# A change to a kernel

A Trainium2 kernel in Tile for eight cores. Each change is traced through the code before it is run; then its result is given, and at the end why.

## The inputs

From the reference program:

~~~python
D_MODEL = 1024
BATCH = 1
SEQ = 512
DEPTH = 2
HEAD_DIM = 128
RET_HEADS = 4
MOBA_HEADS = 4
FOX_HEADS = 8
RET_WIDTH = RET_HEADS * HEAD_DIM
MOBA_WIDTH = MOBA_HEADS * HEAD_DIM
FOX_WIDTH = FOX_HEADS * HEAD_DIM
RET_CHUNK = 128
MOBA_BLOCK = 256
MOBA_TOPK = 3
MOBA_Q_CHUNK = 32
FOX_Q_BLOCK = 128
N_REL_BUCKETS = 32
REL_MAX_DISTANCE = 128
ROPE_BASE = 10000.0
RMS_EPS = 1e-6
GN_EPS = 1e-5
NEG = -1e30
FFN_HIDDEN = ((8 * D_MODEL + 3 * 256 - 1) // (3 * 256)) * 256
N_EVEN = (DEPTH + 1) // 2
N_ODD = DEPTH // 2
EVEN_IN = 4 * RET_WIDTH + 3 * MOBA_WIDTH
ODD_IN = 3 * FOX_WIDTH + FOX_HEADS
kernel_name = "hybrid_retention_moba_fox_block"
_drawn_inputs = setup_float32
def setup_float32(seed: int = 0) -> dict:
    key = jax.random.key(0)
    ks = jax.random.split(key, 15)
    f32 = jnp.float32
    def w(k, shape, fan_in):
        return jax.random.normal(k, shape, f32) * (fan_in ** -0.5)
    def gain(k, shape):
        return 1.0 + 0.05 * jax.random.normal(k, shape, f32)
    return {
        "x": jax.random.normal(ks[0], (BATCH, SEQ, D_MODEL), f32),
        "rel_bias": 0.5 * jax.random.normal(ks[1], (N_REL_BUCKETS, MOBA_HEADS), f32),
        "norm_mix_pre": gain(ks[2], (DEPTH, D_MODEL)),
        "norm_mix_post": gain(ks[3], (DEPTH, D_MODEL)),
        "norm_ffn_pre": gain(ks[4], (DEPTH, D_MODEL)),
        "norm_ffn_post": gain(ks[5], (DEPTH, D_MODEL)),
        "even_w_in": w(ks[6], (N_EVEN, D_MODEL, EVEN_IN), D_MODEL),
        "even_gn": gain(ks[7], (N_EVEN, RET_WIDTH)),
        "even_w_out": w(ks[8], (N_EVEN, RET_WIDTH + MOBA_WIDTH, D_MODEL), RET_WIDTH + MOBA_WIDTH),
        "odd_w_in": w(ks[9], (N_ODD, D_MODEL, ODD_IN), D_MODEL),
        "odd_b_forget": 2.0 + 0.5 * jax.random.normal(ks[10], (N_ODD, FOX_HEADS), f32),
        "odd_w_out": w(ks[11], (N_ODD, FOX_WIDTH, D_MODEL), FOX_WIDTH),
        "ffn_w_in": w(ks[12], (DEPTH, D_MODEL, 2 * FFN_HIDDEN), D_MODEL),
        "ffn_w_out": w(ks[13], (DEPTH, FFN_HIDDEN, D_MODEL), FFN_HIDDEN),
    }
def setup_float32(seed=0):
    import zlib
    import numpy as np
    out = dict(_drawn_inputs(seed))
    spreads = {}
    factors = {}
    for name, (base, spread) in spreads.items():
        noise = np.random.default_rng([zlib.crc32(name.encode()), seed]).standard_normal(out[name].shape)
        drawn = base * np.exp(spread * noise) if base else spread * noise
        out[name] = __import__('jax').numpy.asarray(drawn.astype(out[name].dtype))
    for name, factor in factors.items():
        out[name] = (out[name] * factor).astype(out[name].dtype)
    return out
def setup_inputs():
    return {k: jnp.asarray(v).astype(jnp.bfloat16) for k, v in setup_float32(0).items()}
~~~

## The kernel

This version passes the check below.

~~~python
import math
import ml_dtypes
import numpy as np
from concourse import mybir
import concourse.bass as bass
BF = mybir.dt.bfloat16
F32 = mybir.dt.float32
ACT = mybir.ActivationFunctionType
ALU = mybir.AluOpType
AX = mybir.AxisListType
JA, JB, JC, JD = 4, 5, 8, 6
GROUPS = [list(range(8))]
S, D, HD = 512, 1024, 128
FF, FC = 2816, 352
CH = [(0, 128), (128, 128), (256, 96)]
NEG = -1e30
def input_shard_spec():
    return {}
def _consts():
    bf = ml_dtypes.bfloat16
    ident = np.eye(128)
    perm = np.zeros((128, 128))
    perm[np.arange(128), (np.arange(128) + 64) % 128] = 1.0
    exch = np.eye(128)[::-1]
    i = np.arange(128)
    mask = np.where(i[None, :] <= i[:, None], 0.0, -NEG)
    inv = np.power(10000.0, -np.arange(0, HD, 2, dtype=np.float32) / HD).astype(np.float32)
    ang = np.arange(S, dtype=np.float32)[None, :] * inv[:, None]
    cos = np.concatenate([np.cos(ang), np.cos(ang)], 0)
    sin = np.concatenate([-np.sin(ang), np.sin(ang)], 0)
    packed = np.concatenate([perm, exch, mask, cos, sin], 1).astype(bf)
    log_g = np.log1p(-np.power(2.0, -5.0 - np.arange(4)))
    diff = np.arange(S)[None, :] - i[:, None]
    dec = np.where(diff >= 0, np.exp(log_g[:, None, None] * np.maximum(diff, 0)), 0.0)
    rel = 511 - np.arange(640)
    n = np.maximum(rel, 0)
    nf = np.maximum(n, 1).astype(np.float32)
    large = 16 + (np.log(nf / np.float32(16)) / np.float32(math.log(8)) * 16).astype(np.int32)
    bucket = np.where(n < 16, n, np.minimum(large, 31))
    onehot = (bucket[None, :] == np.arange(32)[:, None]).astype(bf)
    tri = (i[:, None] <= i[None, :]).astype(np.float32)
    return ident.astype(bf), packed, dec.astype(bf), onehot, tri
def kernel(tc, ins, outs):
    nc = tc.nc
    out = outs[0]
    ident_d, packed_d, dec_d, onehot_d, tri_d = (
        nc.inline_tensor(a, name=n) for a, n in zip(_consts(), ("c_ident", "c_packed", "c_dec", "c_onehot", "c_tri")))
    E = mybir.EngineType
    SYNC = mybir.DependencyInfo(mybir.DependencyClass.Sync, mybir.DependencyReason.DATA)
    NLE = "natural_log_exp_and_others"
    with tc.manual_schedule(engines={E.Activation, E.PE, E.SP, E.DVE}), tc.sbuf_pool(name="sb", bufs=1) as pool, \
            tc.sbuf_pool(name="wk", bufs=2) as wk, tc.psum_pool(name="ps", bufs=1) as psum:
        def T(shape, dt, name, tag=None):
            return pool.tile(shape, dt, name=name, tag=tag or name)
        def B(i, shape=(128, S), dt=F32):
            return psum.tile(list(shape), dt, name=f"bank{i}", tag=f"bank{i}")
        xr = [T([128, D], BF, f"xr{t}") for t in range(4)]
        g0row = T([16, 128], BF, "g0row")
        nc.scalar.dma_start(out=g0row[:], in_=ins["norm_mix_pre"].rearrange("l (k p) -> (l k) p", p=128))
        ident = T([128, 128], BF, "ident")
        nc.scalar.dma_start(out=ident[:], in_=ident_d[:])
        for t in range(4):
            nc.sync.dma_start(out=xr[t][:], in_=ins["x"][0, t * 128:(t + 1) * 128, :])
        hp = T([32, 4], BF, "hp")
        nc.sync.dma_start(out=hp[:], in_=ins["rel_bias"][:, :])
        onehot = T([32, 640], BF, "onehot")
        nc.sync.dma_start(out=onehot[:], in_=onehot_d[:])
        nc.scalar.preload_act_table_set(NLE)
        ones = T([128, 128], BF, "ones")
        nc.gpsimd.memset(ones[:], 1.0 / D)
        eps = T([128, 2], F32, "eps")
        nc.gpsimd.memset(eps[:, 0:1], 1e-6)
        nc.gpsimd.memset(eps[:, 1:2], 1e-5)
        jsrc = T([128, S], BF, "jsrc")
        nc.vector.memset(jsrc[:], 0.5)
        def junk(bank, n):
            for _ in range(n):
                nc.tensor.matmul(bank[:], lhsT=ones[:], rhs=jsrc[:], start=True, stop=True)
        pid = nc.partition_id()
        ew = [T([128, 8, 128], BF, f"ew{g}") for g in range(4)]
        w_e = ins["even_w_in"][0].rearrange("(k p) c -> p k c", p=128)
        for g in (2, 0, 1, 3):
            off = pid * 128 + 1536 if g == 3 else pid * 128 + (pid // 4) * 1536 + g * 512
            nc.sync.dma_start(out=ew[g][:], in_=w_e[:, :, bass.ds(off, 128)])
        packed = T([128, 3 * 128 + 2 * 512], BF, "packed")
        nc.sync.dma_start(out=packed[:], in_=packed_d[:])
        perm, exch, mask = packed[:, 0:128], packed[:, 128:256], packed[:, 256:384]
        cosT, sinT = packed[:, 384:896], packed[:, 896:1408]
        dec = T([128, S], BF, "dec")
        nc.sync.dma_start(out=dec[:], in_=dec_d[bass.ds(pid % 4, 1)].rearrange("o p c -> p (o c)"))
        gn = T([128, 1], BF, "gn")
        nc.sync.dma_start(out=gn[:], in_=ins["even_gn"][0, bass.ds((pid % 4) * 128, 128)].rearrange("(p o) -> p o", o=1))
        wi = [T([128, 8, 2, FC], BF, "wi0", "wi"), None]
        wfa = T([128, 8, 2, D], BF, "wfa")
        wfb = T([96, 8, D], BF, "wfb")
        owv = T([128, 8, 129], BF, "owv")
        ow = []
        def issue(loads, n, after=None):
            for _ in range(min(n, len(loads))):
                o, i = loads.pop(0)
                d = nc.sync.dma_start(out=o, in_=i)
                if after is not None:
                    tc.add_manual_dep(d.ins, after.ins.name, SYNC, reason="load window")
        def loads_wo(dst, src):
            v = src.rearrange("(k p) c -> p k c", p=128)
            return [(dst[:, j, :], v[:, j, :]) for j in range(8)]
        def loads_wi(l):
            if l:
                wi[1] = T([128, 8, 2, FC], BF, "wi1", "wi")
            v = ins["ffn_w_in"][l].rearrange("(k p) c -> p k c", p=128)
            return [(wi[l][:, 2 * h:2 * h + 2, j, :], v[:, 2 * h:2 * h + 2, bass.ds(pid * FC + j * FF, FC)])
                    for h in range(4) for j in range(2)]
        def loads_wf(l):
            v = ins["ffn_w_out"][l].rearrange("(r f) c -> f r c", f=FC)
            r = [(wfa[:, j, c, :], v[c * 128:(c + 1) * 128, j, :]) for c in range(2) for j in range(8)]
            return r + [(wfb[:, j, :], v[256:352, j, :]) for j in range(8)]
        def loads_odd():
            v = ins["odd_w_in"][0].rearrange("(k p) c -> p k c", p=128)
            for g in range(2):
                ow.append(T([128, 8, 128], BF, f"ow{g}", f"xr{g}"))
            src = [v[:, :, bass.ds(pid * 128 + g * 1024, 128)] for g in range(3)]
            return [(owv[:, :, 0:128], src[2]), (owv[:, :, 128:129], v[:, :, bass.ds(pid + 3072, 1)]),
                    (ow[0][:], src[0]), (ow[1][:], src[1])]
        ones_h = T([128, 128], BF, "ones_h")
        nc.gpsimd.memset(ones_h[:], 1.0 / HD)
        ones_f = T([128, 128], F32, "ones_f")
        nc.gpsimd.memset(ones_f[:], 1.0)
        rb = T([4, 640], BF, "rb")
        nc.gpsimd.memset(rb[:, 512:640], NEG)
        def rstd(dst, ms, e=0):
            tmp = wk.tile([128, dst.shape[-1]], F32, name="rs_tmp")
            nc.scalar.activation(tmp[:], ms, ACT.Ln, bias=eps[:, e:e + 1])
            return nc.scalar.activation(dst, tmp[:], ACT.Exp, scale=-0.5)
        xT = T([128, 8, 64], F32, "xT")
        att = T([128, S], BF, "att")
        identF = T([128, 128], F32, "identF")
        nc.gpsimd.tensor_copy(out=identF[:], in_=ident[:])
        junk(B(7), 6)
        g0p = B(3, (128, 16), BF)
        nc.tensor.transpose(g0p[:], g0row[:], ident[0:16, 0:16])
        gain0 = T([128, 16], BF, "gain0")
        nc.vector.tensor_copy(out=gain0[:], in_=g0p[:])
        q_ps, k_ps, g_ps = B(0), B(1), B(3)
        v_ps = B(2, (128, 4, 128))
        hT = T([128, 4, 8, 128], BF, "hT")
        ssum, rs0 = T([128, 4], F32, "ssum"), T([128, 4], F32, "rs0")
        for t in range(4):
            sq = wk.tile([128, D], BF, name="sq", tag="t2b")
            nc.scalar.activation(sq[:], xr[t][:], ACT.Square, scale=D ** -0.5, accum_out=ssum[:, t:t + 1])
        def flip(t):
            for h in range(2):
                tp = B(4 + (2 * t + h) % 4, (128, 4, 128), BF)
                for k in range(4):
                    nc.tensor.transpose(tp[:, k, :], xr[t][:, (4 * h + k) * 128:(4 * h + k + 1) * 128], ident[:])
                nc.vector.tensor_tensor(out=hT[:, t, 4 * h:4 * h + 4], in0=tp[:],
                                        in1=gain0[:, 4 * h:4 * h + 4].unsqueeze(2).to_broadcast([128, 4, 128]), op=ALU.mult)
        def proj(w, ps):
            for k in range(8):
                nc.tensor.matmul(ps[:], lhsT=ew[w][:, k], rhs=hT[:, :, k], start=k == 0, stop=k == 7)
        flip(0)
        flip(1)
        rps = B(1, (4, S))
        nc.tensor.matmul(rps[:], lhsT=hp[:], rhs=onehot[:, 0:512], start=True, stop=True)
        nc.scalar.copy(out=rb[:, 0:512], in_=rps[:])
        k_ps = B(1)
        rb_d = nc.dram_tensor("rb_scratch", [4, 640], BF)
        nc.sync.dma_start(out=rb_d[:, :], in_=rb[:])
        rstd(rs0[:], ssum[:])
        flip(2)
        flip(3)
        for t in range(4):
            for k in range(8):
                nc.tensor.matmul(v_ps[:, t], lhsT=hT[:, t, k], rhs=ew[2][:, k], start=k == 0, stop=k == 7)
        vb = T([128, 4, 128], BF, "vb")
        nc.vector.tensor_tensor(out=vb[:], in0=v_ps[:], in1=rs0[:].unsqueeze(2).to_broadcast([128, 4, 128]), op=ALU.mult)
        rp = B(5)
        for t in range(4):
            nc.tensor.matmul(rp[:, t * 128:(t + 1) * 128], lhsT=rs0[:, t:t + 1].to_broadcast([128, 128]), rhs=identF[:], start=True, stop=True)
        rsB = T([128, S], F32, "rsB")
        nc.scalar.copy(out=rsB[:], in_=rp[:])
        proj(0, q_ps)
        qb, kb = T([128, S], BF, "qb"), T([128, S], BF, "kb")
        nc.vector.scalar_tensor_tensor(out=qb[:], in0=q_ps[:], scalar=HD ** -0.5, in1=rsB[:], op0=ALU.mult, op1=ALU.mult)
        proj(1, k_ps)
        nc.vector.tensor_tensor(out=kb[:], in0=k_ps[:], in1=rsB[:], op=ALU.mult)
        xo = T([64, D], BF, "xo")
        nc.gpsimd.dma_start(out=xo[:], in_=ins["x"][0, bass.ds(pid * 64, 64), :])
        grow = T([64, 128], BF, "grow")
        for j, nm in enumerate(("norm_mix_pre", "norm_mix_post", "norm_ffn_pre", "norm_ffn_post")):
            nc.gpsimd.dma_start(out=grow[16 * j:16 * j + 16, :], in_=ins[nm].rearrange("l (k p) -> (l k) p", p=128))
        wo_e = T([128, 8, D], BF, "wo_e", "wo")
        L = loads_wo(wo_e, ins["even_w_out"][0]) + loads_wi(0)
        L += loads_wf(0)
        issue(L, 3)
        toep = T([128, S], BF, "toep")
        base = rb_d[bass.ds(pid % 4, 1), :]
        nc.sync.dma_start(out=toep[:], in_=bass.AP(tensor=base.tensor, offset=base.offset, ap=[[1, 128], [1, S]]))
        issue(L, 11)
        tri = T([128, 128], F32, "tri")
        nc.sync.dma_start(out=tri[:], in_=tri_d[:])
        bfg = T([128, 1], BF, "bfg")
        nc.sync.dma_start(out=bfg[:], in_=ins["odd_b_forget"][0:1, bass.ds(pid, 1)].to_broadcast([128, 1]))
        def softmax_av(banks, qb, kb_, vb, bias_fn, fB, dst):
            order = (3, 2, 1, 0)
            pT = T([128, 4, S], BF, "pT")
            s_ps = {}
            for j, t in enumerate(order):
                n = (t + 1) * 128
                s_ps[t] = B(banks[j], (128, n))
                nc.tensor.matmul(s_ps[t][:], lhsT=qb[:, t * 128:n], rhs=kb_[:, 0:n], start=True, stop=False)
                bias_fn(s_ps[t], t, n)
            o_ps = B(banks[6], (128, S))
            ps = {}
            for t in order:
                n = (t + 1) * 128
                mx = T([128, 1], F32, f"mx{t}")
                p = T([128, n], BF, f"p{t}")
                l = T([128, 1], F32, f"l{t}")
                if fB is not None:
                    s_sb = wk.tile([128, S], F32, name="s_sb", tag="t2a")
                    nc.vector.tensor_tensor_reduce(out=s_sb[:, 0:n], in0=s_ps[t][:], in1=fB[:, 0:n], scale=1.0, scalar=3e38,
                                                   op0=ALU.add, op1=ALU.min, accum_out=mx[:])
                    nc.scalar.activation(p[:], s_sb[:, 0:n], ACT.Exp, bias=mx[:], scale=-1.0, accum_out=l[:])
                else:
                    nc.vector.tensor_reduce(out=mx[:], in_=s_ps[t][:], axis=AX.X, op=ALU.max, negate=True)
                    nc.scalar.activation(p[:], s_ps[t][:], ACT.Exp, bias=mx[:], accum_out=l[:])
                ps[t] = (p, l)
            def finish(j, t):
                p, l = ps[t]
                r = wk.tile([128, 1], F32, name="r")
                nc.vector.reciprocal(r[:], l[:])
                nc.vector.tensor_scalar(out=p[:], in0=p[:], scalar1=r[:], scalar2=None, op0=ALU.mult)
                tp2 = B(banks[4 + j % 2], (128, 4, 128), BF)
                for k in range(t + 1):
                    nc.tensor.transpose(tp2[:, k], p[:, k * 128:(k + 1) * 128], ident[:])
                ts = slice(t * 128, (t + 1) * 128)
                nc.vector.tensor_copy(out=pT[:, 0:t + 1, ts], in_=tp2[:, 0:t + 1])
            def av(t):
                ts = slice(t * 128, (t + 1) * 128)
                for k in range(t + 1):
                    nc.tensor.matmul(o_ps[:, ts], lhsT=vb[:, k], rhs=pT[:, k, ts], start=k == 0, stop=k == t)
            for j, t in enumerate(order):
                finish(j, t)
                if j:
                    av(order[j - 1])
            av(order[3])
            junk(B(banks[4]), JD)
            nc.scalar.copy(out=dst[:, 256:512], in_=o_ps[:, 256:512])
            return nc.vector.tensor_copy(out=dst[:, 0:256], in_=o_ps[:, 0:256])
        with tc.If(pid < 4) as cmp:
            nc.scalar.preload_act_table(ACT.Silu)
            rot, sws, aa, bb = [], [], [], []
            for nm, raw, bk in (("q", qb, 4), ("k", kb, 5)):
                sw = B(bk)
                nc.tensor.matmul(sw[:], lhsT=perm, rhs=raw[:], start=True, stop=True)
                a = T([128, S], BF, f"r_a{nm}")
                nc.vector.tensor_tensor(out=a[:], in0=raw[:], in1=cosT, op=ALU.mult)
                sws.append(sw)
                aa.append(a)
            proj(3, g_ps)
            vs = wk.tile([128, 4], F32, name="r_vs")
            nc.vector.tensor_reduce(out=vs[:], in_=vb[:], axis=AX.X, op=ALU.add)
            for j, nm in enumerate("qk"):
                b = T([128, S], BF, f"r_b{nm}")
                nc.vector.tensor_tensor(out=b[:], in0=sws[j][:], in1=sinT, op=ALU.mult)
                bb.append(b)
            vm = wk.tile([128, 4], F32, name="r_vm")
            nc.vector.tensor_scalar(out=vm[:], in0=vs[:], scalar1=1.0 / HD, scalar2=None, op0=ALU.mult)
            vc = T([128, 4, 128], BF, "r_v")
            nc.gpsimd.tensor_tensor(out=vc[:], in0=vb[:], in1=vm[:].unsqueeze(2).to_broadcast([128, 4, 128]), op=ALU.subtract)
            for j, nm in enumerate("qk"):
                rt = T([128, S], BF, f"r_{nm}")
                nc.vector.tensor_tensor(out=rt[:], in0=aa[j][:], in1=bb[j][:], op=ALU.add)
                rot.append(rt)
            gs = wk.tile([128, S], F32, name="f_gs", tag="t2a")
            nc.vector.tensor_tensor(out=gs[:], in0=g_ps[:], in1=rsB[:], op=ALU.mult)
            sg = T([128, S], BF, "r_sg")
            nc.scalar.activation(sg[:], gs[:], ACT.Silu)
            nc.scalar.preload_act_table_set(NLE)
            pts = []
            for j in range(4):
                n = S - j * 128
                s_ps = B((0, 1, 2, 6)[j], (128, n))
                nc.tensor.matmul(s_ps[:], lhsT=rot[1][:, j * 128:(j + 1) * 128], rhs=rot[0][:, j * 128:], start=True, stop=True)
                p = T([128, n], BF, f"p{3 - j}")
                nc.vector.tensor_tensor(out=p[:], in0=s_ps[:], in1=dec[:, 0:n], op=ALU.mult)
                pts.append(p)
            o_ps = B(7)
            for j in range(4):
                nc.tensor.matmul(o_ps[:, j * 128:], lhsT=vc[:, j], rhs=pts[j][:], start=j == 0, stop=j == 3)
            junk(B(5), 3)
            osq = T([128, S], BF, "r_osq")
            rsd = T([128, S], F32, "r_rsd")
            og = T([128, S], F32, "r_og")
            hs = (slice(0, 256), slice(256, 512))
            var = [B(4, (128, 256)), B(0, (128, 256))]
            for h, c in enumerate(hs):
                nc.scalar.activation(osq[:, c], o_ps[:, c], ACT.Square)
                nc.tensor.matmul(var[h][:], lhsT=ones_h[:], rhs=osq[:, c], start=True, stop=True)
            nc.vector.scalar_tensor_tensor(out=og[:], in0=o_ps[:], scalar=gn[:], in1=sg[:], op0=ALU.mult, op1=ALU.mult)
            tmp = T([128, S], F32, "r_tmp")
            for h, c in enumerate(hs):
                nc.scalar.activation(tmp[:, c], var[h][:], ACT.Ln, bias=eps[:, 1:2])
            for h, c in enumerate(hs):
                nc.scalar.activation(rsd[:, c], tmp[:, c], ACT.Exp, scale=-0.5)
                fin = nc.vector.tensor_tensor(out=att[:, c], in0=og[:, c], in1=rsd[:, c], op=ALU.mult)
            junk(B(5), JC)
        with cmp.Else():
            def bias_e(s_ps, t, n):
                nc.tensor.matmul(s_ps[:], lhsT=exch, rhs=toep[:, S - n:], start=False, stop=True)
            softmax_av((0, 1, 2, 4, 5, 6, 7), qb, kb, vb, bias_e, None, att)
        gp_ = B(6, (128, 64), BF)
        nc.tensor.transpose(gp_[:], grow[:], ident[0:64, 0:64])
        gain = T([128, 8, 8], BF, "gain")
        nc.vector.tensor_copy(out=gain[:].rearrange("p a k -> p (a k)"), in_=gp_[:])
        tpo = B(7, (128, 8, 64), BF)
        for k in range(8):
            nc.tensor.transpose(tpo[:, k, :], xo[:, k * 128:(k + 1) * 128], ident[0:64, 0:64])
        nc.vector.tensor_copy(out=xT[:], in_=tpo[:])
        class Net:
            def __init__(self, cc):
                self.cc, self.i = cc, 0
            def send(self, dst, src, **kw):
                sem = self.cc.sems[self.i]
                self.i += 1
                inc = self.cc.remote_dma_broadcast_einops(dst, src, remote_sem=sem, **kw)
                self.cc.wait_inc(sem, inc, acquire=[dst])
        def A2A(net, e, src):
            net.send(e[:], src.rearrange("p (s t) -> p s t", s=8), rearrange="R p S t -> S p R t")
        def stats(sqs, bank):
            st = B(bank, (128, 64))
            for m in range(8):
                nc.tensor.matmul(st[:], lhsT=ones[:], rhs=sqs[m // (8 // len(sqs))][:, m % (8 // len(sqs))], start=m == 0, stop=m == 7)
            return st
        def out_proj(e, w, mh):
            for m in range(8):
                for r in range(8):
                    nc.tensor.matmul(mh[m // 4][:, m % 4], lhsT=w[:, r, m * 128:(m + 1) * 128], rhs=e[:, r],
                                         start=r == 0, stop=r == 7)
        def post_norm(mh, gpost, bank, n_junk, jbank):
            sqs, us = [], []
            for h in range(2):
                sq = T([128, 4, 64], BF, f"n_sq{h}")
                nc.scalar.activation(sq[:], mh[h][:], ACT.Square)
                u = T([128, 4, 64], F32, f"n_u{h}")
                nc.vector.tensor_tensor(out=u[:], in0=mh[h][:], in1=gain[:, gpost, 4 * h:4 * h + 4].unsqueeze(2).to_broadcast([128, 4, 64]), op=ALU.mult)
                sqs.append(sq)
                us.append(u)
            st = stats(sqs, bank)
            if n_junk:
                junk(B(jbank), n_junk)
            rs = T([128, 64], F32, "n_rs")
            rstd(rs[:], st[:])
            return us, rs
        def residual_gather(net, us, rs, gpre, bufs, rbuf, bank, n_junk, jbank):
            ts, xbs, sqs = [T([128, 2, 64], F32, f"n_t{j}") for j in range(4)], [], []
            rsv = rs[:].unsqueeze(1).to_broadcast([128, 2, 64])
            def scaled(j):
                nc.vector.tensor_tensor(out=ts[j][:], in0=us[j // 2][:, 2 * (j % 2):2 * (j % 2) + 2], in1=rsv, op=ALU.mult)
            def added(j):
                xj = xT[:, 2 * j:2 * j + 2]
                nc.vector.tensor_tensor(out=xj, in0=ts[j][:], in1=xj, op=ALU.add)
                sq = T([128, 2, 64], BF, f"n_q{j}")
                nc.scalar.activation(sq[:], xj, ACT.Square)
                sqs.append(sq)
            def sent(j):
                xb = T([128, 2, 64], BF, f"n_xb{j}")
                nc.vector.tensor_tensor(out=xb[:], in0=xT[:, 2 * j:2 * j + 2],
                                        in1=gain[:, gpre, 2 * j:2 * j + 2].unsqueeze(2).to_broadcast([128, 2, 64]), op=ALU.mult)
                net.send(bufs[j][:], xb[:], repeat="R p k t -> S p k R t")
            scaled(0)
            scaled(1)
            added(0)
            scaled(2)
            sent(0)
            added(1)
            scaled(3)
            sent(1)
            added(2)
            added(3)
            sent(2)
            sent(3)
            st = stats(sqs, bank)
            junk(B(jbank), n_junk)
            rs2 = T([128, 64], F32, "n_rs2")
            i = rstd(rs2[:], st[:])
            net.send(rbuf[:], rs2[:], repeat="R p t -> S p R t")
            return (lambda k: bufs[k // 2][:, k % 2].rearrange("p r t -> p (r t)")), i
        def ffn(net, l, hk, rbuf, ex, mh, loads):
            gp, up = [B(2), B(3), B(4)], [B(5), B(6), B(7)]
            rsb = rbuf[:].rearrange("p r t -> p (r t)")
            def mm(k0, k1, c):
                o, w = CH[c]
                for j, ps in ((0, gp[c]), (1, up[c])):
                    for k in range(k0, k1):
                        nc.tensor.matmul(ps[0:w], lhsT=wi[l][:, k, j, o:o + w], rhs=hk(k), start=k == 0, stop=k == 7)
            nc.scalar.preload_act_table(ACT.Silu)
            for c in range(3):
                mm(0, 2, c)
            for c in range(3):
                mm(2, 8, c)
                o, w = CH[c]
                gs = wk.tile([128, S], F32, name="f_gs", tag="t2a")
                nc.vector.tensor_tensor(out=gs[0:w], in0=gp[c][0:w], in1=rsb[0:w], op=ALU.mult)
                sg = wk.tile([128, S], BF, name="f_sg")
                nc.scalar.activation(sg[0:w], gs[0:w], ACT.Silu)
                us = wk.tile([128, S], BF, name="f_us")
                nc.vector.tensor_tensor(out=us[0:w], in0=up[c][0:w], in1=rsb[0:w], op=ALU.mult)
                h = T([128, S], BF, f"f_h{c}")
                i = nc.vector.tensor_tensor(out=h[0:w], in0=us[0:w], in1=sg[0:w], op=ALU.mult)
                A2A(net, ex[c], h[0:w])
                issue(loads, (4, 3, 16)[c], i)
            nc.scalar.preload_act_table_set(NLE)
            for c in range(2):
                for m in range(8):
                    for r in range(8):
                        nc.tensor.matmul(mh[m // 4][:, m % 4], lhsT=wfa[:, r, c, m * 128:(m + 1) * 128], rhs=ex[c][:, r],
                                             start=c == 0 and m % 4 == 0 and r == 0, stop=False, skip_group_check=True)
            for m in range(8):
                for r in range(8):
                    nc.tensor.matmul(mh[m // 4][:, m % 4], lhsT=wfb[:, r, m * 128:(m + 1) * 128], rhs=ex[2][:, r],
                                     start=False, stop=m % 4 == 3 and r == 7, skip_group_check=True)
        gbuf = [T([128, 2, 8, 64], BF, f"gb{h}") for h in range(4)]
        abuf = [T([128, 2, 8, 64], BF, f"ab{h}") for h in range(4)]
        rg, ra = T([128, 8, 64], F32, "rg"), T([128, 8, 64], F32, "ra")
        ea = T([128, 8, 64], BF, "ea")
        ex = [T([w, 8, 64], BF, f"ex{c}") for c, (_, w) in enumerate(CH)]
        with tc.collective(replica_groups=GROUPS, sems=14, shared_outs=[b[:] for b in (ea, *gbuf, *abuf, *ex, rg, ra)]) as cc:
            net = Net(cc)
            A2A(net, ea, att[:])
            mh = [B(0, (128, 4, 64)), B(1, (128, 4, 64))]
            issue(L, 6, fin)
            out_proj(ea, wo_e, mh)
            us, rs = post_norm(mh, 2, 2, JA, 5)
            hk, i = residual_gather(net, us, rs, 4, gbuf, rg, 3, JB, 5)
            issue(L, 6, i)
            mh = [B(0, (128, 4, 64)), B(1, (128, 4, 64))]
            L += loads_odd()
            ffn(net, 0, hk, rg, ex, mh, L)
            us, rs = post_norm(mh, 6, 2, JA, 5)
            hk, i = residual_gather(net, us, rs, 1, abuf, ra, 3, JB, 5)
        wo_o = T([128, 8, D], BF, "wo_o", "wo")
        L = loads_wo(wo_o, ins["odd_w_out"][0]) + loads_wi(1) + loads_wf(1)
        issue(L, 20, i)
        rsb = ra[:].rearrange("p r t -> p (r t)")
        q1, k1 = B(2), B(3)
        v1 = [B(0, (128, 2, 129)), B(1, (128, 2, 129))]
        for k in range(8):
            for t in range(4):
                nc.tensor.matmul(v1[t // 2][:, t % 2], lhsT=hk(k)[:, t * 128:(t + 1) * 128], rhs=owv[:, k],
                                 start=k == 0 and t % 2 == 0, stop=k == 7 and t % 2 == 1, skip_group_check=True)
        rc = B(4, (128, 4))
        for t in range(4):
            nc.tensor.matmul(rc[:, t:t + 1], lhsT=rsb[:, t * 128:(t + 1) * 128], rhs=ones_f[:, 0:1], start=True, stop=True)
        rcol = T([128, 4], F32, "rcol")
        nc.vector.tensor_scalar(out=rcol[:], in0=rc[:], scalar1=1.0 / 128, scalar2=None, op0=ALU.mult)
        for w, ps in ((ow[0], q1), (ow[1], k1)):
            for k in range(8):
                nc.tensor.matmul(ps[:], lhsT=w[:, k], rhs=hk(k), start=k == 0, stop=k == 7)
        z = T([128, 4], F32, "z")
        for h in range(2):
            nc.vector.tensor_tensor(out=z[:, 2 * h:2 * h + 2], in0=v1[h][:, :, 128], in1=rcol[:, 2 * h:2 * h + 2], op=ALU.mult)
        nc.vector.tensor_scalar(out=z[:], in0=z[:], scalar1=bfg[:], scalar2=None, op0=ALU.add)
        za, ze, zl, lf, lc = (T([128, 4], F32, n) for n in ("za", "ze", "zl", "lf", "lc"))
        nc.scalar.activation(za[:], z[:], ACT.Abs)
        nc.scalar.activation(ze[:], za[:], ACT.Exp, scale=-1.0)
        nc.scalar.activation(zl[:], ze[:], ACT.Ln, bias=ones_f[:, 0:1])
        vb = T([128, 4, 128], BF, "o_v", "vb")
        for h in range(2):
            nc.vector.tensor_tensor(out=vb[:, 2 * h:2 * h + 2], in0=v1[h][:, :, 0:128],
                                    in1=rcol[:, 2 * h:2 * h + 2].unsqueeze(2).to_broadcast([128, 2, 128]), op=ALU.mult)
        nc.vector.scalar_tensor_tensor(out=lf[:], in0=z[:], scalar=0.0, in1=zl[:], op0=ALU.min, op1=ALU.subtract)
        nc.vector.tensor_copy(out=lc[:, 0:1], in_=lf[:, 0:1])
        for t in range(1, 3):
            nc.vector.tensor_tensor(out=lc[:, t:t + 1], in0=lc[:, t - 1:t], in1=lf[:, t:t + 1], op=ALU.add)
        qb = T([128, S], BF, "o_q", "qb")
        nc.vector.scalar_tensor_tensor(out=qb[:], in0=q1[:], scalar=-HD ** -0.5, in1=rsb, op0=ALU.mult, op1=ALU.mult)
        fps = B(4)
        for t in range(4):
            ts = slice(t * 128, (t + 1) * 128)
            nc.tensor.matmul(fps[:, ts], lhsT=lf[:, t:t + 1].to_broadcast([128, 128]), rhs=tri[:], start=True, stop=t == 0)
            if t:
                nc.tensor.matmul(fps[:, ts], lhsT=lc[:, t - 1:t].to_broadcast([128, 128]), rhs=ones_f[:], start=False, stop=True)
        fB = T([128, S], F32, "fB", "ew0")
        nc.scalar.copy(out=fB[:], in_=fps[:])
        kb = T([128, S], BF, "o_k", "kb")
        nc.vector.tensor_tensor(out=kb[:], in0=k1[:], in1=rsb, op=ALU.mult)
        def bias_o(s_ps, t, n):
            nc.tensor.matmul(s_ps[:, n - 128:n], lhsT=ident[:], rhs=mask, start=False, stop=True)
        att2 = T([128, S], BF, "att2")
        fin = softmax_av((5, 6, 7, 0, 1, 2, 3), qb, kb, vb, bias_o, fB, att2)
        zs = T([64, D], BF, "zs", "ew1")
        with tc.collective(replica_groups=GROUPS, sems=9, shared_outs=[b[:] for b in (ea, *gbuf, *ex, rg)]) as cc:
            net = Net(cc)
            A2A(net, ea, att2[:])
            mh = [B(0, (128, 4, 64)), B(1, (128, 4, 64))]
            issue(L, 5, fin)
            out_proj(ea, wo_o, mh)
            us, rs = post_norm(mh, 3, 2, JA, 5)
            hk, i = residual_gather(net, us, rs, 5, gbuf, rg, 3, JB, 5)
            issue(L, 6, i)
            mh = [B(0, (128, 4, 64)), B(1, (128, 4, 64))]
            ffn(net, 1, hk, rg, ex, mh, L)
            us, rs = post_norm(mh, 7, 2, 0, 5)
        zall = T([64, 8, D], BF, "zall", "wo")
        with tc.collective(replica_groups=GROUPS, sems=2, shared_outs=[zall[:]]) as cc:
            net = Net(cc)
            for h in range(2):
                t = T([128, 4, 64], F32, f"z_t{h}", f"n_t{h}")
                nc.vector.tensor_tensor(out=t[:], in0=us[h][:], in1=rs[:].unsqueeze(1).to_broadcast([128, 4, 64]), op=ALU.mult)
                xb = T([128, 4, 64], BF, f"z_x{h}", f"n_xb{h}")
                nc.vector.tensor_tensor(out=xb[:], in0=t[:], in1=xT[:, 4 * h:4 * h + 4], op=ALU.add)
                zp = B(3 + h, (64, 4, 128), BF)
                for k in range(4):
                    nc.tensor.transpose(zp[:, k], xb[:, k], ident[:])
                c = slice(h * 512, (h + 1) * 512)
                zc = zs[:, c].rearrange("p (k c) -> p k c", k=4)
                if h:
                    nc.scalar.copy(out=zc, in_=zp[:])
                else:
                    nc.vector.tensor_copy(out=zc, in_=zp[:])
                net.send(zall[:, :, c], zs[:, c], repeat="R p c -> S p R c")
                nc.sync.dma_start(out=out[0].rearrange("(r p) c -> p r c", p=64)[:, :, c], in_=zall[:, :, c])
~~~

## The check

Each version is built for the chip and then run in the instruction-level simulator with its race detector on. The run must end, and the outputs must be finite and agree with the reference within bounds. A version can fail by a data race, a semaphore race, a deadlock, NaN or inf, wrong values, a read of memory that it has not written, or a refusal by the build. The simulator fills memory that was never written with NaN and refuses most reads of bytes that still belong to an earlier tile. Tile gives a tile its slot at its first write; tiles of one tag take their slots in the order in which the code first writes them, while other ready work may be reordered; a deadlock over slots is found when the kernel is built.

## Change 1, to the kernel above

~~~diff
--- before.py
+++ after.py
@@ -8,7 +8,7 @@
 ACT = mybir.ActivationFunctionType
 ALU = mybir.AluOpType
 AX = mybir.AxisListType
-JA, JB, JC, JD = 4, 5, 8, 6
+JA, JB, JC, JD = 7, 0, 8, 5
 GROUPS = [list(range(8))]
 S, D, HD = 512, 1024, 128
 FF, FC = 2816, 352
@@ -38,7 +38,7 @@
     large = 16 + (np.log(nf / np.float32(16)) / np.float32(math.log(8)) * 16).astype(np.int32)
     bucket = np.where(n < 16, n, np.minimum(large, 31))
     onehot = (bucket[None, :] == np.arange(32)[:, None]).astype(bf)
-    tri = (i[:, None] <= i[None, :]).astype(np.float32)
+    tri = (i[:, None] <= i[None, :]).astype(bf)
     return ident.astype(bf), packed, dec.astype(bf), onehot, tri
 def kernel(tc, ins, outs):
     nc = tc.nc
@@ -125,6 +125,8 @@
         nc.gpsimd.memset(ones_h[:], 1.0 / HD)
         ones_f = T([128, 128], F32, "ones_f")
         nc.gpsimd.memset(ones_f[:], 1.0)
+        one_b = T([128, 128], BF, "one_b")
+        nc.gpsimd.memset(one_b[:], 1.0)
         rb = T([4, 640], BF, "rb")
         nc.gpsimd.memset(rb[:, 512:640], NEG)
         def rstd(dst, ms, e=0):
@@ -135,7 +137,7 @@
         att = T([128, S], BF, "att")
         identF = T([128, 128], F32, "identF")
         nc.gpsimd.tensor_copy(out=identF[:], in_=ident[:])
-        junk(B(7), 6)
+        junk(B(7), 4)
         g0p = B(3, (128, 16), BF)
         nc.tensor.transpose(g0p[:], g0row[:], ident[0:16, 0:16])
         gain0 = T([128, 16], BF, "gain0")
@@ -152,7 +154,8 @@
                 tp = B(4 + (2 * t + h) % 4, (128, 4, 128), BF)
                 for k in range(4):
                     nc.tensor.transpose(tp[:, k, :], xr[t][:, (4 * h + k) * 128:(4 * h + k + 1) * 128], ident[:])
-                nc.vector.tensor_tensor(out=hT[:, t, 4 * h:4 * h + 4], in0=tp[:],
+                eng = nc.vector
+                eng.tensor_tensor(out=hT[:, t, 4 * h:4 * h + 4], in0=tp[:],
                                         in1=gain0[:, 4 * h:4 * h + 4].unsqueeze(2).to_broadcast([128, 4, 128]), op=ALU.mult)
         def proj(w, ps):
             for k in range(8):
@@ -182,7 +185,8 @@
         qb, kb = T([128, S], BF, "qb"), T([128, S], BF, "kb")
         nc.vector.scalar_tensor_tensor(out=qb[:], in0=q_ps[:], scalar=HD ** -0.5, in1=rsB[:], op0=ALU.mult, op1=ALU.mult)
         proj(1, k_ps)
-        nc.vector.tensor_tensor(out=kb[:], in0=k_ps[:], in1=rsB[:], op=ALU.mult)
+        def k_out():
+            nc.vector.tensor_tensor(out=kb[:], in0=k_ps[:], in1=rsB[:], op=ALU.mult)
         xo = T([64, D], BF, "xo")
         nc.gpsimd.dma_start(out=xo[:], in_=ins["x"][0, bass.ds(pid * 64, 64), :])
         grow = T([64, 128], BF, "grow")
@@ -195,8 +199,8 @@
         toep = T([128, S], BF, "toep")
         base = rb_d[bass.ds(pid % 4, 1), :]
         nc.sync.dma_start(out=toep[:], in_=bass.AP(tensor=base.tensor, offset=base.offset, ap=[[1, 128], [1, S]]))
-        issue(L, 11)
-        tri = T([128, 128], F32, "tri")
+        issue(L, 15)
+        tri = T([128, 128], BF, "tri")
         nc.sync.dma_start(out=tri[:], in_=tri_d[:])
         bfg = T([128, 1], BF, "bfg")
         nc.sync.dma_start(out=bfg[:], in_=ins["odd_b_forget"][0:1, bass.ds(pid, 1)].to_broadcast([128, 1]))
@@ -217,7 +221,7 @@
                 p = T([128, n], BF, f"p{t}")
                 l = T([128, 1], F32, f"l{t}")
                 if fB is not None:
-                    s_sb = wk.tile([128, S], F32, name="s_sb", tag="t2a")
+                    s_sb = T([128, S if t > 1 else n], F32, f"s_sb{t}", f"xr{t}" if t > 1 else None)
                     nc.vector.tensor_tensor_reduce(out=s_sb[:, 0:n], in0=s_ps[t][:], in1=fB[:, 0:n], scale=1.0, scalar=3e38,
                                                    op0=ALU.add, op1=ALU.min, accum_out=mx[:])
                     nc.scalar.activation(p[:], s_sb[:, 0:n], ACT.Exp, bias=mx[:], scale=-1.0, accum_out=l[:])
@@ -225,11 +229,13 @@
                     nc.vector.tensor_reduce(out=mx[:], in_=s_ps[t][:], axis=AX.X, op=ALU.max, negate=True)
                     nc.scalar.activation(p[:], s_ps[t][:], ACT.Exp, bias=mx[:], accum_out=l[:])
                 ps[t] = (p, l)
-            def finish(j, t):
+            def normed(t):
                 p, l = ps[t]
                 r = wk.tile([128, 1], F32, name="r")
                 nc.vector.reciprocal(r[:], l[:])
                 nc.vector.tensor_scalar(out=p[:], in0=p[:], scalar1=r[:], scalar2=None, op0=ALU.mult)
+            def flipped(j, t):
+                p = ps[t][0]
                 tp2 = B(banks[4 + j % 2], (128, 4, 128), BF)
                 for k in range(t + 1):
                     nc.tensor.transpose(tp2[:, k], p[:, k * 128:(k + 1) * 128], ident[:])
@@ -239,33 +245,49 @@
                 ts = slice(t * 128, (t + 1) * 128)
                 for k in range(t + 1):
                     nc.tensor.matmul(o_ps[:, ts], lhsT=vb[:, k], rhs=pT[:, k, ts], start=k == 0, stop=k == t)
-            for j, t in enumerate(order):
-                finish(j, t)
-                if j:
-                    av(order[j - 1])
-            av(order[3])
+            junk(B(banks[4]), 5)
+            normed(3)
+            normed(2)
+            flipped(0, 3)
+            normed(1)
+            flipped(1, 2)
+            av(3)
+            normed(0)
+            flipped(2, 1)
+            av(2)
+            flipped(3, 0)
+            av(1)
+            av(0)
             junk(B(banks[4]), JD)
             nc.scalar.copy(out=dst[:, 256:512], in_=o_ps[:, 256:512])
             return nc.vector.tensor_copy(out=dst[:, 0:256], in_=o_ps[:, 0:256])
         with tc.If(pid < 4) as cmp:
             nc.scalar.preload_act_table(ACT.Silu)
             rot, sws, aa, bb = [], [], [], []
-            for nm, raw, bk in (("q", qb, 4), ("k", kb, 5)):
+            vs = wk.tile([128, 4], F32, name="r_vs")
+            vm = wk.tile([128, 4], F32, name="r_vm")
+            def swapped(nm, raw, bk):
                 sw = B(bk)
                 nc.tensor.matmul(sw[:], lhsT=perm, rhs=raw[:], start=True, stop=True)
+                sws.append(sw)
+            def by_cos(nm, raw):
                 a = T([128, S], BF, f"r_a{nm}")
                 nc.vector.tensor_tensor(out=a[:], in0=raw[:], in1=cosT, op=ALU.mult)
-                sws.append(sw)
                 aa.append(a)
-            proj(3, g_ps)
-            vs = wk.tile([128, 4], F32, name="r_vs")
-            nc.vector.tensor_reduce(out=vs[:], in_=vb[:], axis=AX.X, op=ALU.add)
-            for j, nm in enumerate("qk"):
+            def by_sin(j, nm):
                 b = T([128, S], BF, f"r_b{nm}")
                 nc.vector.tensor_tensor(out=b[:], in0=sws[j][:], in1=sinT, op=ALU.mult)
                 bb.append(b)
-            vm = wk.tile([128, 4], F32, name="r_vm")
+            swapped("q", qb, 4)
+            by_cos("q", qb)
+            nc.vector.tensor_reduce(out=vs[:], in_=vb[:], axis=AX.X, op=ALU.add)
             nc.vector.tensor_scalar(out=vm[:], in0=vs[:], scalar1=1.0 / HD, scalar2=None, op0=ALU.mult)
+            k_out()
+            by_sin(0, "q")
+            by_cos("k", kb)
+            swapped("k", kb, 5)
+            proj(3, g_ps)
+            by_sin(1, "k")
             vc = T([128, 4, 128], BF, "r_v")
             nc.gpsimd.tensor_tensor(out=vc[:], in0=vb[:], in1=vm[:].unsqueeze(2).to_broadcast([128, 4, 128]), op=ALU.subtract)
             for j, nm in enumerate("qk"):
@@ -280,7 +302,7 @@
             pts = []
             for j in range(4):
                 n = S - j * 128
-                s_ps = B((0, 1, 2, 6)[j], (128, n))
+                s_ps = B((0, 2, 6, 5)[j], (128, n))
                 nc.tensor.matmul(s_ps[:], lhsT=rot[1][:, j * 128:(j + 1) * 128], rhs=rot[0][:, j * 128:], start=True, stop=True)
                 p = T([128, n], BF, f"p{3 - j}")
                 nc.vector.tensor_tensor(out=p[:], in0=s_ps[:], in1=dec[:, 0:n], op=ALU.mult)
@@ -288,7 +310,7 @@
             o_ps = B(7)
             for j in range(4):
                 nc.tensor.matmul(o_ps[:, j * 128:], lhsT=vc[:, j], rhs=pts[j][:], start=j == 0, stop=j == 3)
-            junk(B(5), 3)
+            junk(B(5), 1)
             osq = T([128, S], BF, "r_osq")
             rsd = T([128, S], F32, "r_rsd")
             og = T([128, S], F32, "r_og")
@@ -306,9 +328,10 @@
                 fin = nc.vector.tensor_tensor(out=att[:, c], in0=og[:, c], in1=rsd[:, c], op=ALU.mult)
             junk(B(5), JC)
         with cmp.Else():
+            k_out()
             def bias_e(s_ps, t, n):
                 nc.tensor.matmul(s_ps[:], lhsT=exch, rhs=toep[:, S - n:], start=False, stop=True)
-            softmax_av((0, 1, 2, 4, 5, 6, 7), qb, kb, vb, bias_e, None, att)
+            softmax_av((0, 2, 4, 5, 6, 7, 3), qb, kb, vb, bias_e, None, att)
         gp_ = B(6, (128, 64), BF)
         nc.tensor.transpose(gp_[:], grow[:], ident[0:64, 0:64])
         gain = T([128, 8, 8], BF, "gain")
@@ -409,7 +432,7 @@
                 h = T([128, S], BF, f"f_h{c}")
                 i = nc.vector.tensor_tensor(out=h[0:w], in0=us[0:w], in1=sg[0:w], op=ALU.mult)
                 A2A(net, ex[c], h[0:w])
-                issue(loads, (4, 3, 16)[c], i)
+                issue(loads, (3, 3, 16)[c], i)
             nc.scalar.preload_act_table_set(NLE)
             for c in range(2):
                 for m in range(8):
@@ -433,7 +456,7 @@
             out_proj(ea, wo_e, mh)
             us, rs = post_norm(mh, 2, 2, JA, 5)
             hk, i = residual_gather(net, us, rs, 4, gbuf, rg, 3, JB, 5)
-            issue(L, 6, i)
+            issue(L, 9, i)
             mh = [B(0, (128, 4, 64)), B(1, (128, 4, 64))]
             L += loads_odd()
             ffn(net, 0, hk, rg, ex, mh, L)
@@ -441,22 +464,27 @@
             hk, i = residual_gather(net, us, rs, 1, abuf, ra, 3, JB, 5)
         wo_o = T([128, 8, D], BF, "wo_o", "wo")
         L = loads_wo(wo_o, ins["odd_w_out"][0]) + loads_wi(1) + loads_wf(1)
-        issue(L, 20, i)
+        issue(L, 26, i)
         rsb = ra[:].rearrange("p r t -> p (r t)")
         q1, k1 = B(2), B(3)
         v1 = [B(0, (128, 2, 129)), B(1, (128, 2, 129))]
+        rc = B(4, (128, 4))
+        rcol = T([128, 4], F32, "rcol")
+        def one(w, ps, k):
+            nc.tensor.matmul(ps[:], lhsT=w[:, k], rhs=hk(k), start=k == 0, stop=k == 7)
         for k in range(8):
             for t in range(4):
                 nc.tensor.matmul(v1[t // 2][:, t % 2], lhsT=hk(k)[:, t * 128:(t + 1) * 128], rhs=owv[:, k],
                                  start=k == 0 and t % 2 == 0, stop=k == 7 and t % 2 == 1, skip_group_check=True)
-        rc = B(4, (128, 4))
+            if k < 6:
+                one(ow[0], q1, k)
         for t in range(4):
             nc.tensor.matmul(rc[:, t:t + 1], lhsT=rsb[:, t * 128:(t + 1) * 128], rhs=ones_f[:, 0:1], start=True, stop=True)
-        rcol = T([128, 4], F32, "rcol")
         nc.vector.tensor_scalar(out=rcol[:], in0=rc[:], scalar1=1.0 / 128, scalar2=None, op0=ALU.mult)
-        for w, ps in ((ow[0], q1), (ow[1], k1)):
-            for k in range(8):
-                nc.tensor.matmul(ps[:], lhsT=w[:, k], rhs=hk(k), start=k == 0, stop=k == 7)
+        one(ow[0], q1, 6)
+        one(ow[0], q1, 7)
+        for k in range(8):
+            one(ow[1], k1, k)
         z = T([128, 4], F32, "z")
         for h in range(2):
             nc.vector.tensor_tensor(out=z[:, 2 * h:2 * h + 2], in0=v1[h][:, :, 128], in1=rcol[:, 2 * h:2 * h + 2], op=ALU.mult)
@@ -470,17 +498,23 @@
             nc.vector.tensor_tensor(out=vb[:, 2 * h:2 * h + 2], in0=v1[h][:, :, 0:128],
                                     in1=rcol[:, 2 * h:2 * h + 2].unsqueeze(2).to_broadcast([128, 2, 128]), op=ALU.mult)
         nc.vector.scalar_tensor_tensor(out=lf[:], in0=z[:], scalar=0.0, in1=zl[:], op0=ALU.min, op1=ALU.subtract)
-        nc.vector.tensor_copy(out=lc[:, 0:1], in_=lf[:, 0:1])
         for t in range(1, 3):
-            nc.vector.tensor_tensor(out=lc[:, t:t + 1], in0=lc[:, t - 1:t], in1=lf[:, t:t + 1], op=ALU.add)
+            nc.vector.tensor_tensor(out=lc[:, t:t + 1], in0=(lf if t == 1 else lc)[:, t - 1:t], in1=lf[:, t:t + 1], op=ALU.add)
+        hl = T([128, 2, 6], BF, "hl")
+        for src, o, n in ((lf, 0, 4), (lc, 4, 2)):
+            c = src[:, 0:4] if o == 0 else src[:, 1:3]
+            nc.vector.tensor_copy(out=hl[:, 0, o:o + n], in_=c)
+            nc.vector.tensor_tensor(out=hl[:, 1, o:o + n], in0=c, in1=hl[:, 0, o:o + n], op=ALU.subtract)
         qb = T([128, S], BF, "o_q", "qb")
         nc.vector.scalar_tensor_tensor(out=qb[:], in0=q1[:], scalar=-HD ** -0.5, in1=rsb, op0=ALU.mult, op1=ALU.mult)
         fps = B(4)
         for t in range(4):
             ts = slice(t * 128, (t + 1) * 128)
-            nc.tensor.matmul(fps[:, ts], lhsT=lf[:, t:t + 1].to_broadcast([128, 128]), rhs=tri[:], start=True, stop=t == 0)
-            if t:
-                nc.tensor.matmul(fps[:, ts], lhsT=lc[:, t - 1:t].to_broadcast([128, 128]), rhs=ones_f[:], start=False, stop=True)
+            cols = [(t, tri)] + ([((0, 4, 5)[t - 1], one_b)] if t else [])
+            for j, (c, m) in enumerate(cols):
+                for e in range(2):
+                    nc.tensor.matmul(fps[:, ts], lhsT=hl[:, e, c:c + 1].to_broadcast([128, 128]), rhs=m[:],
+                                     start=j == 0 and e == 0, stop=j == len(cols) - 1 and e == 1)
         fB = T([128, S], F32, "fB", "ew0")
         nc.scalar.copy(out=fB[:], in_=fps[:])
         kb = T([128, S], BF, "o_k", "kb")
~~~

### Trace

1. The diff, hunk by hunk.
- `JA, JB, JC, JD = 7, 0, 8, 5`: junk matmul counts; JB is now 0.
- `tri` constant and its tile: F32 to bf16. New `one_b` [128,128] BF, memset by gpsimd.
- `junk(B(7), 4)`; `eng = nc.vector` is an alias only.
- The `kb` write moves into `k_out()`, called in both `If` and `Else`. This touches bank1 and tag `kb`.
- `issue(L, 15)`, later `(3, 3, 16)`, `issue(L, 9, i)`, `issue(L, 26, i)`: load windows on SP.
- `s_sb`: from wk `t2a` to `s_sb{t}`, under tags `xr2`, `xr3` for t=2,3 and its own name for t=0,1.
- `finish` splits into `normed` and `flipped`, reordered, with five added junk matmuls.
- The retention branch is reordered; score banks become (0,2,6,5); `junk(B(5),1)`. Else banks become (0,2,4,5,6,7,3).
- Odd projection: `one()` interleaves `q1` with `v1`; `rc` and `rcol` are created earlier.
- `lc[:,0:1]` is gone; `hl` [128,2,6] BF holds hi and lo parts; the `fps` matmuls are bf16.

2. JB = 0. `junk(B(jbank), n_junk)` with 0 makes a bank5 tile that nothing writes. Does it block bank5 for ffn's `up` tile? A tile takes its slot at its first write, so this one takes none. The original `q_ps, k_ps, g_ps = B(0), B(1), B(3)` also leaves its bank1 tile unwritten, because `k_ps = B(1)` is rebound after `rps`. No slot is held.

3. `k_out` and bank1. `proj(1, k_ps)` writes bank1 before the `If`; it is read by `in0=k_ps[:], in1=rsB[:]` in the If code and again in the Else code. The tile therefore stays live across both branches, until the `If`/`Else` ends. Does anything inside the If want bank1? The old list (0,1,2,6) would have, but the new scores use (0,2,6,5), `sw` uses 4 and 5, `g_ps` 3, `var` 4 and 0, `o_ps` 7, junk 5. In Else the list is 0,2,4,5, then 6,7, then 3. The next bank1 tile is `mh = [B(0..), B(1..)]`, after both branches. No slot cycle.

4. Who writes `kb` before it is read? In the If, `k_out()` comes before `by_cos("k", kb)` and `swapped("k", kb, 5)`. In the Else it comes first, before `softmax_av` reads `kb_[:, 0:n]`. Each core runs one branch and writes all 512 columns. The tile is first written in the If and written again in Else, the shape that `att` also has. The operands are one PSUM and one SBUF input on VectorE, within the Trainium skill's PSUM page limit of at most one PSUM tensor input.

5. Retention branch cycles. PE order: swap q, swap k, `proj(3)`, scores. DVE order: `by_cos q`, `vs`, `vm`, `k_out`, `by_sin q`, `by_cos k`, `by_sin k`. Swap k waits on `k_out`, which waits on `proj(1)`, earlier on PE. `by_sin q` waits on swap q, also earlier. `vs` and `vm` are created and written sooner; `vs` is reduced before `vm` reads it, and the gpsimd subtract follows. Bank5: `rp` was released by the `rsB` copy; sw k is released by `by_sin(1)`; score j=3 (128 columns) follows, then junk after the `o_ps` matmuls, which already need `pts[3]`. No cycle.

6. Else and odd softmax banks. Even: scores t=3..0 in 0,2,4,5; junk in bank 6; `tp2` in 6,7,6,7; `o_ps` in 3. `g_ps` took bank3 in the If and its last reader is `gs`, so `o_ps` can follow. Odd: scores 5,6,7,0; junk and `tp2` in 1,2; `o_ps` in 3. Bank1 held `v1[1]`, read out for `z` and `vb` before the scores start. Bank2 held `q1`, read by `qb`; bank3 held `k1`, read by `kb`. All those DVE reads precede `normed(3)` on DVE, so PE's junk and transposes have no wait on later DVE work.

7. Softmax order. `normed(3)`, `normed(2)`, then `flipped(0,3)` reads p3. `normed(1)` precedes `flipped(2,1)`, and `normed(0)` precedes `flipped(3,0)`. `av(3)` follows flipped 3, `av(2)` follows flipped 2, `av(1)` and `av(0)` follow theirs. Each `av(t)` reads `pT[:, k, ts]` for k ≤ t, exactly the blocks copied. The tag `r` with two buffers: r for t=1 waits on r for t=3, whose reader is an earlier DVE multiply. bank `tp2` j=2 waits on the copy for j=0, an earlier DVE instruction. Order holds.

8. `s_sb`. For t=3,2 the tile is [128,512] F32, 2048 bytes; `xr{t}` is 1024 bf16, also 2048 bytes. The last readers of xr2 and xr3 are the Square activations and `flip(2)`, `flip(3)`. `ow` takes only xr0 and xr1. For t=1,0 the shapes are [128,256] and [128,128], and writes and reads use `0:n`. In the even call `fB` is None, so none are made. `tag or name` turns None into the name. Closed.

9. Load counts, l=0: 8 + 8 + 24 = 40. Issues 3, 15, 6, 9 give 33; `loads_odd` makes 11 remaining; then 3, 3, 5. Before `out_proj` 18 cover `wo_e` (8); before ffn 33 cover wi (16) and all of wfa (32); the last wfb entry goes out in the c=2 issue, before the wfb matmuls in the code. `owv`, `ow` follow there too. l=1: 26, 5, 6 give 37, then 3: complete. The 26 include ten wfa loads, whose overwritten bytes were last read by the layer 0 ffn, an ordinary WAR on matmuls already earlier in code. The wo and wi slots likewise come free from earlier reads. No load is read before it is issued.

10. Interleaved projection. `q1` in bank2 starts at k=0, runs k=0..5 inside the loop, then 6 and 7 with stop at 7. `v1` accumulates in banks 0 and 1. By the PSUM page, a start clears only its own bank, so the interleaving cannot clear another group's bits. `rc` in bank4 is written after and copied to `rcol` before `fps` reuses bank4.

11. `hl`. t=1: lc[1] = lf[0]+lf[1]; t=2: lc[2] = lc[1]+lf[2]. hl columns 0..3 hold lf, 4..5 hold lc[:,1:3]; the lo half is the fp32 value minus the bf16 hi. Unwritten lc[:,0] and lc[:,3] are not read. The offsets are `(0, 4, 5)[t - 1]`: t=1 gets lf[0], t=2 lc[1], t=3 lc[2], equal to the old `lc[:, t-1]`. Flags: t=0 has start at e=0 and stop at e=1; t=1..3 have four matmuls, one start, one stop. Each start clears bits only after the earlier column group is finished, and the data remain. Hi plus lo keeps about 16 bits; 0/1 in bf16 is exact. Both matmul operands are bf16; the `tri` DMA is bf16 to bf16, so SP makes no cast. `one_b` is fully memset long before.

12. Space. Growth is 256 + 32 + 1536 − 256, about 1.5 KiB. A tally of all tags gives near 200,000 bytes against about 212,992 usable, so it is not within 5 KiB of the limit.

13. Weighing. No fault was found. The riskiest new access is bank1 being held across both branches; it closes with `B((0, 2, 6, 5)[j], (128, n))` and the Else list without 1. The second is the hi/lo column map, closed by `(0, 4, 5)[t - 1]`. What remains open is how the builder treats `kb`, first written inside the If; `att` is built in the same form. The forecast is a pass.

Verdict before the run: it passes the check (chance of passing: 88 in 100).

### Result

The version passed the check.

## Why change 1 passed

A near version deadlocked:

~~~text
concourse.bass_interp.DeadlockException: Deadlock detected!
Tile bank1_380 (needed by I-381, InstMatmult from kernel.py::306) is waiting for a slot of tag 'bank1' (without tag= or offset=, a tile's tag is its name) of pool 'ps' (bufs=1); all of that tag's slots are held by bank1_217.
If the tiles on a line above must be live at the same time, raise bufs= for their tag or give some of them another tag.
Core 0, ins I-383, InstTensorTensor from kernel.py::308 deadlocked waiting for instruction I-381, InstMatmult from kernel.py::306 to complete in instruction I-383
[cut]
~~~

From that version to this one:

~~~diff
--- before.py
+++ after.py
@@ -303,5 +303,5 @@
             for j in range(4):
                 n = S - j * 128
-                s_ps = B((0, 1, 2, 6)[j], (128, n))
+                s_ps = B((0, 2, 6, 5)[j], (128, n))
                 nc.tensor.matmul(s_ps[:], lhsT=rot[1][:, j * 128:(j + 1) * 128], rhs=rot[0][:, j * 128:], start=True, stop=True)
                 p = T([128, n], BF, f"p{3 - j}")
@@ -332,5 +332,5 @@
             def bias_e(s_ps, t, n):
                 nc.tensor.matmul(s_ps[:], lhsT=exch, rhs=toep[:, S - n:], start=False, stop=True)
-            softmax_av((0, 1, 2, 4, 5, 6, 7), qb, kb, vb, bias_e, None, att)
+            softmax_av((0, 2, 4, 5, 6, 7, 3), qb, kb, vb, bias_e, None, att)
         gp_ = B(6, (128, 64), BF)
         nc.tensor.transpose(gp_[:], grow[:], ident[0:64, 0:64])
~~~

The change moves the evacuation of `k_ps` from before the `If` into `k_out()`, called in both branches. `proj(1, k_ps)` fills bank1 ahead of the `If`, and `in0=k_ps[:], in1=rsB[:]` reads it again in the Else code. Tag `bank1` has one slot, and a tile written before the `If` and read inside it holds it until the `If`/`Else` ends.

No other bank1 tile may therefore be first written inside the If or inside the Else. `B((0, 2, 6, 5)[j], (128, n))` keeps the retention scores off bank1, and together with the Else list without 1 that is what keeps this version right.

The near version had `(0, 1, 2, 6)[j]` there. Its message names `bank1_380`, needed by a matmult, waiting while `bank1_217` holds the slot; a tensor-tensor two lines further on waits for that matmult. By the line numbers of the hunk above, these are the j=1 score and its `dec` multiply. `bank1_217` is `k_ps`: the only other bank1 tile written before the score, `rps`, was read out before `proj(1, k_ps)` could take the slot. The end of the `If`/`Else`, which would free it, comes later than the score that waits.

In the kernel before the change the score list with bank1 was safe because `kb` was computed before the `If`, so bank1 was free. The Else list also drops bank1: there `k_out()` runs first, but the tile is held until the `If`/`Else` ends; that edit alone is not run. The rule comes from the message, the stated slot rule and the Tile page, by which a tile written before an `If` and used inside it keeps its bytes until that `If` ends.

On a chip. No chip run of this version is shown, and a pass in the simulator leaves that open.

The trace in hindsight. The forecast was right. Step 3 decided it: bank1 stays live across both branches, and the old list would have wanted it. The result settles the doubt in step 13 about `kb` first written inside the If.

Step 9 needed a recount. "The 26 include ten wfa loads": `loads_wo` gives 8 and `loads_wi(1)` 8, so 26 reach 10 of the `loads_wf` entries, which is right; "all of wfa (32)" counts 8+8+16 and "33" covers one wfb entry, also right. "makes 11 remaining" is 40−33+4 = 11, right; and "the last wfb entry goes out in the c=2 issue" is right too: after 33, seven wfb loads remain, three at c=0, three at c=1, one at c=2, so the words hold.

The 18 that step 9 gives before `out_proj` leaves out `issue(L, 6, fin)`, which makes it 24; `wo_e` needs only the first 8, so the conclusion stands. Step 12's tally of 200,000 was not shown.

To carry over. When the PSUM read of a tile written before an `If` is moved into both arms, treat its bank as held until the `If`/`Else` ends, and, where the tag has one slot, check that no other tile of that tag is first written in either arm.
